# A change to a kernel

A Trainium2 kernel in raw Bass. Each change is traced through the code before it is run; then its result is given, and at the end why.

## The inputs

From the reference program:

~~~python
D_MODEL = 1024
BATCH = 1
SEQ = 256
DEPTH = 2
DEC_BATCH = 8
DEC_SEQ = 4
PAST_LEN = 2048
PAGE_SIZE = 128
N_EVEN = (DEPTH + 1) // 2
N_ODD = DEPTH // 2
SSD_HEAD_DIM = 64
SSD_WIDTH = D_MODEL
SSD_HEADS = SSD_WIDTH // SSD_HEAD_DIM
SSD_GROUPS = 2
SSD_STATE = 128
SSD_CONV = 4
SSD_CHUNK = 128
CONV_DIM = SSD_WIDTH + 2 * SSD_GROUPS * SSD_STATE
ATT_HEAD_DIM = 64
ATT_HEADS = D_MODEL // ATT_HEAD_DIM
ATT_KV_HEADS = 4
ATT_REP = ATT_HEADS // ATT_KV_HEADS
WINDOW = 128
Q_DIM = ATT_HEADS * ATT_HEAD_DIM
KV_DIM = ATT_KV_HEADS * ATT_HEAD_DIM
IN_DIM = SSD_WIDTH + CONV_DIM + SSD_HEADS + Q_DIM + 2 * KV_DIM
MIX_DIM = SSD_WIDTH + Q_DIM
RWKV_HEAD = 64
RWKV_HEADS = D_MODEL // RWKV_HEAD
DECAY_LORA = 64
ICLR_LORA = 64
GATE_LORA = 128
RWKV_GN_EPS = 64e-5
D_FF = 2816
N_EXPERTS = 8
TOP_K = 2
EXPERT_FF = 2816
RMS_EPS = 1e-6
NEG_INF = -1e30
kernel_name = 'hybrid_ssd_swa_rwkv7_moe_step'
~~~

The reference program's inputs, by name, type and shape:

~~~text
x_prompt: float32 [1, 256, 1024]
x_sample: float32 [8, 4, 1024]
state_ssm: float32 [1, 8, 16, 64, 128]
state_conv: float32 [1, 8, 3, 1536]
cache_swa_k: float32 [1, 8, 128, 4, 64]
cache_swa_v: float32 [1, 8, 128, 4, 64]
state_wkv: float32 [1, 8, 16, 64, 64]
state_shift: float32 [1, 8, 1024]
norm_mix: float32 [2, 1024]
norm_ffn: float32 [2, 1024]
w_in: float32 [1, 1024, 4112]
conv_w: float32 [1, 4, 1536]
conv_b: float32 [1, 1536]
dt_bias: float32 [1, 16]
a_log: float32 [1, 16]
d_skip: float32 [1, 16]
ssd_norm: float32 [1, 1024]
q_norm: float32 [1, 64]
k_norm: float32 [1, 64]
attn_sinks: float32 [1, 16]
w_out: float32 [1, 2048, 1024]
ffn_gate: float32 [1, 1024, 2816]
ffn_up: float32 [1, 1024, 2816]
ffn_down: float32 [1, 2816, 1024]
rwkv_mu: float32 [1, 6, 1024]
rwkv_w0: float32 [1, 1024]
rwkv_w1: float32 [1, 1024, 64]
rwkv_w2: float32 [1, 64, 1024]
rwkv_a0: float32 [1, 1024]
rwkv_a1: float32 [1, 1024, 64]
rwkv_a2: float32 [1, 64, 1024]
rwkv_g1: float32 [1, 1024, 128]
rwkv_g2: float32 [1, 128, 1024]
rwkv_kk: float32 [1, 1024]
rwkv_ka: float32 [1, 1024]
rwkv_rk: float32 [1, 16, 64]
rwkv_wr: float32 [1, 1024, 1024]
rwkv_wk: float32 [1, 1024, 1024]
rwkv_wv: float32 [1, 1024, 1024]
rwkv_wo: float32 [1, 1024, 1024]
rwkv_ln_w: float32 [1, 1024]
rwkv_ln_b: float32 [1, 1024]
moe_router: float32 [1, 1024, 8]
moe_gate: float32 [1, 8, 1024, 2816]
moe_up: float32 [1, 8, 1024, 2816]
moe_down: float32 [1, 8, 2816, 1024]
~~~

## The kernel

This version passes the check below. Parts that the changes do not touch are left out, as marked.

~~~python
import numpy as np
from contextlib import ExitStack
import concourse.bass as bass
from concourse import mybir
F32 = mybir.dt.float32
F32R = mybir.dt.float32r
U32 = mybir.dt.uint32
I32 = mybir.dt.int32
ALU = mybir.AluOpType
ACT = mybir.ActivationFunctionType
AX = mybir.AxisListType.X
P = 128
D = 1024
KT = D // P
TP = 256
DB, DL = 8, 4
TS = DB * DL
T = TP + TS
# ... lines 19 to 24 left out
NE = 8
EPS = 1e-6
GN_EPS = 64e-5
NEG = -1e30
# ... lines 29 to 34 stand in the diff
def const_table():
    cols, at = [], 0
    def put(name, a):
        nonlocal at
# ... lines 39 to 45 left out
    put("ident", np.eye(P))
# ... lines 47 to 64 left out
    put("iota", np.tile(np.arange(P), (P, 1)) * 1.0)
# ... lines 66 to 105 left out
def decoder_trunk(nc, a, out):
    with ExitStack() as ctx:
        def sb(name, n, dt=F32, parts=P):
            return ctx.enter_context(nc.sbuf_tensor(name, [parts, n], dt))
        sems = {}
        def sem(name):
            if name not in sems:
                sems[name] = ctx.enter_context(nc.semaphore(name))
            return sems[name]
# ... lines 115 to 121 left out
        ps = ctx.enter_context(nc.psum_tensor("ps", [P, 8, 512], F32))
        with nc.sbuf_tensor("ring", [P, RING * SLOT], F32) as ring, nc.sbuf_tensor("h", [P, KT * T], F32) as hb:
            ARENA = (nc.sbuf_bytes_remaining - 64) // 4
            with nc.sbuf_tensor("arena", [P, ARENA], F32) as ar:
                pass
        MS, GU = 4, 4096
        rest_ring, hsel_, rest_arena = sb("rest_ring", RING * SLOT, F32R), sb("hsel", KT * T, F32R), sb("rest_arena", SLOT, F32R)
        mhead_, actTm_ = sb("head", 2 * SLOT, F32R), sb("actT_split", 1024, F32R)
        moe = sb("moe", ARENA - 3 * SLOT - 1024)
        def C(name, rows=P):
            o, n = CONST_COLS[name]
            return cst[0:rows, o:o + n]
# ... lines 134 to 138 left out
        ident = C("ident")
# ... lines 140 to 149 left out
        def moe_area(n):
            o = pos[0]
            pos[0] += n
            assert pos[0] <= ARENA - 3 * SLOT - 1024, pos[0]
            return moe[:, o:o + n]
# ... lines 155 to 192 left out
        SA = eb_area[:, 0:512]
# ... lines 194 to 248 left out
        BK = A4f[0:64, 3072:4096]
        z1T, y1 = [tm1[i][:, 0:256].rearrange("p (k t) -> p k t", t=TS) for i in range(2)]
        pos[0] = 0
        mslot = [slot(2), slot(1), slot(0), ar[:, 0:SLOT]]
# ... lines 253 to 278 stand in the diff
            if part == "dn":
                return FC * j + c
            return (2 * FC + 2) * j + (2 * c + 2 if c else 0)
        const_dram, attn_dram = a["consts"], a["attn_masks"]
# ... lines 283 to 320 left out
        core = []
# ... lines 322 to 463 left out
        def _(sp):
# ... lines 465 to 471 left out
            def load_ffn_down(c):
# ... lines 473 to 475 left out
                sp.dma_start(ring[:, o + GU:o + SLOT], a["ffn_w"][c][:, GU:SLOT]).then_inc(sem(f"ffn_down_loaded{c % RING}"), 16)
            for n, (name, _, src, w) in enumerate(items):
                if n == 0:
                    continue
                if name.startswith("ffn") and int(name[3:]) >= RING:
                    c = int(name[3:])
                    emptied(sp, base[f"FU{c - RING}"] + 3)
                    sp.dma_start(slot(n, GU), src[:, 0:GU]).then_inc(sem(f"slot_loaded{n % RING}"), 16)
# ... lines 484 to 500 left out
                if name.startswith("ffn"):
                    sp.dma_start(slot(n, GU), src[:, 0:GU]).then_inc(sem(f"slot_loaded{n % RING}"), 16)
# ... lines 503 to 508 left out
            def load_part(j, e, c, part):
                s = c % MS
                o, n = (0, GU) if part == "gu" else (GU, SLOT - GU)
                sp.wait_ge(sem(f"{part}_slot_free{s}"), (uses[s] * j) + c // MS + 1)
# ... lines 513 to 523 left out
            def slot_freed():
                s = next(free_parts)
                sp.sem_inc(sem(f"gu_slot_free{s}"), 1)
                sp.sem_inc(sem(f"dn_slot_free{s}"), 1)
# ... lines 528 to 532 left out
            sp.wait_ge(sem("s_wkv_out"), 16)
            slot_freed()
            emptied(sp, base["N4"])
            slot_freed()
# ... lines 537 to 543 stand in the diff
                    load_expert(j, e)
            sp.wait_ge(sem("y_final"), 1)
            sp.dma_start(out["y"], xb[:, :]).then_inc(sem("y_stored"), 16)
            sp.wait_ge(sem("y_stored"), 16)
        @block.gpsimd
        def _(pool):
            def store(dst, src):
                pool.dma_start(dst, src).then_inc(sem("l0_stored"), 16)
            for n_, val in enumerate((EPS, HD * EPS, GN_EPS)):
# ... lines 553 to 603 left out
            for g in range(4):
                pool.wait_ge(sem("xt_ready"), 2 * g + 2)
                for lv in range(1, 6):
                    for q in range(2):
# ... lines 608 to 611 left out
                        nc.gpsimd.tensor_tensor(
                            Xl[:, 4 * q:4 * q + 4, :], Xt[g % 2][:, 4 * q:4 * q + 4, :],
                            C(f"lev{lv}").unsqueeze(1).broadcast_to([P, 4, P]), ALU.mult).then_inc(sem("xl_ready"), 1)
# ... lines 615 to 619 left out
            bmk = C("bmask", 64).unsqueeze(2).broadcast_to([64, DB, HD])
            for hd in range(NH):
                if hd >= 2:
                    full(pool, base[f"sS{hd - 2}"])
                nc.gpsimd.tensor_tensor(UVm[hd % 2], UV[:, hd * HD:(hd + 1) * HD].unsqueeze(1).broadcast_to([64, DB, HD]),
                                        bmk, ALU.mult).then_inc(sem("uvm_ready"), 1)
            pool.wait_ge(sem("swkv_ready"), NH)
            pool.dma_start(out["s_wkv"], W("wkv")).then_inc(sem("s_wkv_out"), 16)
            pool.wait_ge(sem("p_wkv_out"), 16)
            pool.wait_ge(sem("ssm0_out"), 16)
            pool.wait_ge(sem("ssm1_out"), 16)
# ... lines 631 to 636 stand in the diff
            n_act = [0]
            def link(ins):
                n_act[0] += 1
                ins.then_inc(sem("act_link"), 1)
                act.wait_ge(sem("act_link"), n_act[0])
            def squares(dst, src, need, name, n=KT):
                for k in range(n):
                    need(k)
                    A(dst[:, k, :], src[:, k, :], ACT.Square).then_inc(sem(name), 1)
            def root(g, dst, scale, eps):
                full(act, g)
                A(dst, bank(g)[:, 0:T], ACT.Sqrt, scale=scale, bias=eps).then_inc(freesem(g), 1)
            def inverse_roots(gs, dsts, scale, eps, signal):
                for g, dst in zip(gs, dsts):
                    full(act, g)
                    A(dst, bank(g)[:, 0:T], ACT.Ln, scale=scale, bias=eps).then_inc(freesem(g), 1)
                emptied(act, gs[-1])
                for dst in dsts:
                    A(dst, dst, ACT.Exp, scale=-0.5).then_inc(sem(signal), 1)
# ... lines 656 to 665 left out
            for t in range(KT):
                g = base["Z"] + t
                full(act, g)
                A(z[:, t, :], bank(g)[:, 0:T], ACT.Silu).then_inc(freesem(g), 1)
# ... lines 670 to 676 left out
            for t in range(CT):
# ... lines 678 to 682 left out
                A(pad[t % 4][:, 3:3 + TP], bank(g)[:, 0:TP], ACT.Copy).then_inc(sem("pad_half"), 1)
                act.wait_ge(sem("pad_half"), t + 1)
                A(pad[t % 4][:, 3 + TP:padw].rearrange("p (b n) -> p b n", n=7)[:, :, 3:7],
                  bank(g)[:, TP:T].rearrange("p (b l) -> p b l", l=DL), ACT.Copy).then_inc(freesem(g), 1)
                emptied(act, g)
                act.sem_inc(sem("pad_ready"), 1)
# ... lines 689 to 693 left out
            for t in range(12):
                g = base["Q"] + t
                full(act, g)
                dst = qT[:, t, :] if t < 8 else kT[:, t - 8, :]
                A(dst, bank(g)[:, 0:T], ACT.Copy).then_inc(sem("qk_raw"), 1)
                A(qksq[:, t, :], bank(g)[:, 0:T], ACT.Square).then_inc(freesem(g), 1)
            for c, (t0, n) in enumerate(TOK):
                g = base["V"] + c
                full(act, g)
                A(vtok[0:n, c, :], bank(g)[0:n, 0:256], ACT.Copy).then_inc(freesem(g), 1)
# ... lines 704 to 712 left out
            A(TM[0:TS, 2, :], tmv[0:TS, 2, :], ACT.Copy).then_inc(freesem(g), 1)
            g = base["BT"]
            full(act, g)
            A(Btok[:, 0:2, :], bank(g)[:, :].rearrange("p (c n) -> p c n", c=2), ACT.Copy).then_inc(freesem(g), 1)
            full(act, g + 1)
            A(Btok[0:TS, 2, :], bank(g + 1)[0:TS, 0:256], ACT.Copy).then_inc(freesem(g + 1), 1)
            for gg in range(2):
                g = base["H1"] + gg
                full(act, g)
                A(H1T[:, gg * 512:(gg + 1) * 512], bank(g), ACT.Copy).then_inc(freesem(g), 1)
            g = base["ES"]
            full(act, g)
            A(abq[0], bank(g), ACT.Copy).then_inc(sem("ab_ready"), 1)
# ... lines 726 to 750 left out
            for j in range(4):
# ... lines 752 to 758 left out
                for u in ((0,), (1,), (2, 3), ())[j]:
                    n = P if u < 2 else TS
                    dst = (SA if u < 2 else SBn).rearrange("p (n r l) -> p n r l", r=2, l=DL)[:, :, u % 2, :]
# ... lines 762 to 817 left out
                    A(actT[n % 4][0], prod[n % 4], ACT.Copy).then_inc(sem("act_head"), 1)
            squares(sq3, x, lambda k: emptied(act, base[f"FD{FC - 1}"] + k), "sq_ready")
            inverse_roots([base["N3"]], [rs[0]], 1.0 / D, eps_cols[EPS], "rs_ready")
            for nm, fn, dst, bias in (("w", ACT.Tanh, sw, "w0"), ("a", ACT.Copy, aT, "a0"), ("g", ACT.Sigmoid, gT, None)):
# ... lines 822 to 827 left out
                for t in range(KT):
                    g = base["R" + nm] + t
                    full(act, g)
                    if bias:
                        A(dst[:, t, :], bank(g)[:, 0:T], ACT.Sigmoid, bias=v(bias, t)).then_inc(freesem(g), 1)
                    else:
                        A(dst[:, t, :], bank(g)[:, 0:T], ACT.Copy).then_inc(freesem(g), 1)
            for t in range(KT):
                g = base["Rk"] + t
                full(act, g)
                A(k1[:, t, :], bank(g)[:, 0:T], ACT.Copy).then_inc(freesem(g), 1)
            for t in range(KT):
# ... lines 840 to 843 left out
                A(rT[:, t, :], bank(g)[:, 0:T], ACT.Copy).then_inc(freesem(g), 1)
            for t in range(KT):
                root(base["KN"] + t, vT[:, t, :], 1.0, 0.0)
            for t in range(KT):
# ... lines 848 to 850 left out
                A(vT[:, t, :], bank(g)[:, 0:T], ACT.Copy).then_inc(freesem(g), 1)
# ... lines 852 to 861 left out
            def out_of(g, dst, src, fn=ACT.Copy):
                full(act, g)
                A(dst, src, fn).then_inc(freesem(g), 1)
            act.wait_ge(sem("tilde_ready"), KT)
            act.wait_ge(sem("pinv_ready"), KT)
            for name, which in core:
                g = base[(name, *which)]
                if name == "VT":
                    c, u = which
                    dst = (v1, b1, k1t)[u // 2]
# ... lines 872 to 886 left out
                elif name == "sZY":
# ... lines 888 to 890 left out
                    A(y1.rearrange("p k (b l) -> p (k b) l", l=DL), zy[:, :, 1, :], ACT.Copy).then_inc(freesem(g), 1)
                elif name == "sVT":
# ... lines 893 to 895 left out
                    if n < 2:
                        A(v1s[:, o], bank(g)[0:TS, :], ACT.Copy)
                        A(UV[TS:64, o], bank(g)[0:TS, :], ACT.Copy).then_inc(freesem(g), 1)
                    else:
                        r = 0 if n < 4 else TS
                        A(BK[r:r + TS, o], bank(g)[0:TS, :], ACT.Copy).then_inc(freesem(g), 1)
# ... lines 902 to 911 left out
                              1.0 / HD, eps_cols[GN_EPS], "gn_rs")
            squares(xi[0], x, lambda k: emptied(act, base[f"WR{k}"]), "sq_ready")
            inverse_roots([base["N4"]], [rs[0]], 1.0 / D, eps_cols[EPS], "rs_ready")
            for n in range(6):
# ... lines 916 to 927 stand in the diff
                if part == "dn" and c >= 2:
                    act.wait_ge(sem(f"dn_slot_free{(c - 2) % MS}"), uses[(c - 2) % MS] * j + (c - 2) // MS + 2)
                for i in pieces:
                    w = piece_width(c, part)
                    o = i * w + (GU if part == "dn" else 0)
# ... lines 933 to 948 stand in the diff
                heads(j, 1, "gu", range(2))
                for c in range(FC + 1):
# ... lines 951 to 970 stand in the diff
            rows_out(njobs)
        @block.vector
        def _(dve):
            V = nc.vector
            n_dve = [0]
            def link(ins):
                n_dve[0] += 1
                ins.then_inc(sem("dve_link"), 1)
                dve.wait_ge(sem("dve_link"), n_dve[0])
            n_norm = [0]
            def norm(g, wname, signal, n, tile_signal=None):
# ... lines 982 to 984 left out
                for k in range(KT):
                    last = V.scalar_tensor_tensor(h[:, k, :], x[:, k, :], v(wname, k), rs[0], ALU.mult, ALU.mult)
                    if tile_signal:
                        last.then_inc(sem(tile_signal), 1)
                if tile_signal:
                    return
                last.then_inc(sem(signal), 1)
# ... lines 992 to 1012 left out
            V.tensor_scalar(dtt[0], bank(g)[0:16, 0:T], v("dtb", 0, 0, 16), None, ALU.add).then_inc(freesem(g), 1)
# ... lines 1014 to 1035 left out
            V.tensor_tensor(dtt[4][:, TP:T].rearrange("p (b l) -> p b l", l=DL), asm[:, :, 3:4].broadcast_to([16, DB, DL]),
                            asm, ALU.subtract).then_inc(sem("wend_arg"), 1)
# ... lines 1038 to 1117 left out
            for gg in range(2):
                g = base["FP"] + gg
                hv = H1T[:, gg * 512:(gg + 1) * 512]
# ... lines 1121 to 1142 left out
            def att_scores(j):
# ... lines 1144 to 1149 left out
                for u in range(4):
                    nk = 128 * (u // 2 + 1)
                    area_ = PP[s][:, 0:512] if u < 2 else PP[s][:, 512:1536]
                    dst = area_.rearrange("p (n r k) -> p n r k", n=2, r=2)[:, :, u % 2, :]
# ... lines 1154 to 1249 left out
                    dve.wait_ge(sem("act_head"), n + 1)
                    V.tensor_tensor(actT[n % 4][1], prod[n % 4], actT[n % 4][0].bitcast(F32), ALU.subtract)\
                        .then_inc(sem("act_split"), 1)
# ... lines 1253 to 1281 left out
                V.tensor_scalar(h[:, t, :], k1[:, t, :], v("kk", t), None, ALU.mult).then_inc(sem("kk_raw"), 1)
# ... lines 1283 to 1323 left out
            for name, which in core:
# ... lines 1325 to 1343 left out
                elif name == "A":
                    gg, p_ = which
                    for q in range(2):
                        full(dve, g + q)
                        V.tensor_tensor(A3[gg % 2][:, 2 * p_ + q, :, :].rearrange("p a t -> p (a t)"), bank(g + q)[:, 0:384],
                                        C("m4")[:, 128:512], ALU.mult).then_inc(freesem(g + q), 1)
                elif name == "LM":
# ... lines 1351 to 1357 left out
                    V.tensor_tensor(mq, mq, bank(g).rearrange("p (h t) -> p h t", t=P), ALU.add).then_inc(freesem(g), 1)
                elif name == "QS":
# ... lines 1360 to 1370 left out
                    for par in range(2):
                        pr = slice(64 * par, 64 * par + 64)
                        dst = new[pr] if c and cc else Sd[pr, ks, par, :]
# ... lines 1374 to 1377 left out
                elif name == "sA":
                    for n in range(4):
                        full(dve, g + n)
                        V.tensor_tensor(A4f[0:TS, 0:2048].rearrange("p (i r m) -> p i r m", i=8, r=2)[:, 4 * (n // 2):4 * (n // 2) + 4, n % 2, :],
                                        bank(g + n)[0:TS, :].rearrange("p (h m) -> p h m", h=4),
                                        C("m4s", TS).unsqueeze(1).broadcast_to([TS, 4, 4 * TS]), ALU.mult).then_inc(freesem(g + n), 1)
                elif name == "sX":
                    for par in range(2):
                        full(dve, g + par)
                        V.tensor_tensor(Xt2[:, par:NH:2, :], bank(g + par)[0:TS, 0:256].rearrange("p (h t) -> p h t", t=TS),
                                        C("lows", TS).unsqueeze(1).broadcast_to([TS, 8, TS]), ALU.mult).then_inc(freesem(g + par), 1)
# ... lines 1389 to 1395 left out
                elif name == "sM":
# ... lines 1397 to 1400 left out
                    V.tensor_tensor(M2, M2, bc16("ident"), ALU.add)
                    V.tensor_tensor(Mt2, Mt2, bc16("ident"), ALU.add).then_inc(sem("m2_ready"), 1)
                    dve.wait_ge(sem("m2_ready"), 1)
                elif name == "sL" and which == (1,):
                    full(dve, g)
                    V.tensor_tensor(M2, M2, bank(g)[0:TS, :].rearrange("p (h t) -> p h t", t=TS), ALU.add).then_inc(freesem(g), 1)
# ... lines 1407 to 1417 left out
            for t in range(KT):
# ... lines 1419 to 1423 left out
                dve.sem_inc(sem("y_centred"), 1)
            for t in range(KT):
                dve.wait_ge(sem("gn_rs"), t + 1)
                link(V.scalar_tensor_tensor(yT[:, t, :], yT[:, t, :], v("lnw", t), xi[1][:, t, :], ALU.mult, ALU.mult))
                link(V.scalar_tensor_tensor(yT[:, t, :], yT[:, t, :], v("lnb", t), rT[:, t, :], ALU.add, ALU.add))
                V.tensor_tensor(yT[:, t, :], yT[:, t, :], gT[:, t, :], ALU.mult).then_inc(sem("yg_ready"), 1)
            for m in range(KT):
                residual(base[f"WR{m}"], m)
                for hd in (2 * m, 2 * m + 1):
                    g = base[f"sS{hd}"]
                    r0 = 64 * (hd % 2)
                    full(dve, g)
                    sv = wk[r0:r0 + 64, hd // 2]
                    V.tensor_tensor(sv, sv, bank(g)[r0:r0 + 64, :].rearrange("p (b v) -> p b v", b=DB), ALU.add).then_inc(freesem(g), 1)
                    emptied(dve, g)
                    dve.sem_inc(sem("swkv_ready"), 1)
# ... lines 1440 to 1445 stand in the diff
            lv3 = bank(g)[:, 0:24].rearrange("p (c e) -> p c e", c=3)
            V.tensor_copy(lg[:, 0:2, :], lv3[:, 0:2, :])
            V.tensor_copy(lg[0:TS, 2, :], lv3[0:TS, 2, :]).then_inc(freesem(g), 1)
            emptied(dve, g)
            io8 = C("iota")[:, 0:NE]
            for c, (t0, n) in enumerate(TOK):
                link(V.max(mx[0:n, c, :], lg[0:n, c, :]))
                link(V.max_index(ixu[0:n, c, :], mx[0:n, c, :], lg[0:n, c, :]))
                V.tensor_tensor(gt[0:n, c, 0:1], mx[0:n, c, 1:2], mx[0:n, c, 0:1], ALU.subtract)
                link(V.tensor_copy(ixf[0:n, c, :], ixu[0:n, c, :]))
                V.tensor_scalar(oh1[0:n, c, :], io8[0:n], ixf[0:n, c, 0:1], None, ALU.is_equal)
                link(V.tensor_scalar(oh2[0:n, c, :], io8[0:n], ixf[0:n, c, 1:2], None, ALU.is_equal))
                ins = V.tensor_tensor(selm[0:n, c, :], oh1[0:n, c, :], oh2[0:n, c, :], ALU.add)
            ins.then_inc(sem("gate_arg"), 1)
            dve.wait_ge(sem("gate_exp"), 1)
            for c, (t0, n) in enumerate(TOK):
                link(V.tensor_scalar(gt[0:n, c, 2:3], gt[0:n, c, 1:2], 1.0, None, ALU.add))
# ... lines 1463 to 1465 left out
                link(V.scalar_tensor_tensor(comb[0:n, c, :], oh2[0:n, c, :], gt[0:n, c, 3:4], comb[0:n, c, :], ALU.mult, ALU.add))
# ... lines 1467 to 1469 left out
            for c, (t0, n) in enumerate(TOK):
                link(V.scalar_tensor_tensor(rank[0:n, c, :], rv[0:n, c, :], 1000.0, selm[0:n, c, :], ALU.add, ALU.mult))
                link(V.tensor_scalar(rank[0:n, c, :], rank[0:n, c, :], -1000.0, None, ALU.add))
                V.tensor_copy(rankJ[0:n, c, 0:NE], rank[0:n, c, :])
# ... lines 1474 to 1507 stand in the diff
                V.tensor_copy(cur[:, 1, 0:2], combJ[:, 0:2, bass.ds(j, 1)].rearrange("p c a -> p (c a)"))
# ... lines 1509 to 1516 stand in the diff
                s, w = c % MS, piece_width(c, part)
                for i in pieces:
                    o = i * w + (GU if part == "dn" else 0)
                    dve.wait_ge(sem(f"{part}_head"), pieces_to(j, c, part) + i + 1)
                    V.tensor_tensor(mrest[s][:, o:o + w], mslot[s][:, o:o + w], mhead[c % 2][:, o:o + w].bitcast(F32),
                                    ALU.subtract).then_inc(sem(f"{part}_split"), 1)
# ... lines 1523 to 1537 stand in the diff
            with dve.Fori(0, njobs) as j:
                rests(j, 0, "gu", range(4))
# ... lines 1540 to 1562 stand in the diff
                    if c >= FC - 1:
                        token_rests(j + 1, c - FC + 1)
            add_scattered(njobs)
            dve.wait_ge(sem("scattered"), KT * njobs + KT + 1)
            dve.sem_inc(sem("y_final"), 1)
        @block.tensor
        def _(pe):
# ... lines 1570 to 1573 left out
            def mm(o, l, r, start=True, stop=True, skip=False):
                return nc.tensor.matmul(o, l, r, start=start, stop=stop, skip_group_check=skip)
            def done(ins, g):
                ins.then_inc(fullsem(g), 1)
            def colsum(g, name, src, sems_, n0, ntiles=KT, t0=0):
# ... lines 1579 to 1627 left out
                ins = nc.tensor.transpose(b[0:n, c * 96:(c + 1) * 96], SC[0:96, t0:t0 + n], C("ident")[0:96, 0:96])
# ... lines 1629 to 1638 left out
            for u in range(2):
                g = base["BT"] + u
                b = take(g)
                for c in ((0, 1) if u == 0 else (2,)):
                    t0, n = TOK[c]
# ... lines 1644 to 1748 left out
                        ins = nc.tensor.transpose(b[:, w * 160 + 128:w * 160 + 160], SBn[:, jj * P:(jj + 1) * P], C("ident")[0:TS, 0:TS])
# ... lines 1750 to 1843 left out
            for c in range(FC + 1):
                if c < FC:
                    pe.wait_ge(sem("ffn_gu_split"), 2 * c + 2)
                    o0, h0 = (where[f"ffn{c}"] % RING) * SLOT, (c % 2) * SLOT
                    wh, wr = (t.rearrange("p (k s n) -> p s k n", s=2, k=KT) for t in
                              (mhead_[:, h0:h0 + GU], rest_ring[:, o0:o0 + GU]))
                    for u in range(2):
                        us = slice(u * P, (u + 1) * P)
# ... lines 1852 to 1861 left out
                if c:
                    cd = c - 1
                    pe.wait_ge(sem("ffn_dn_split"), cd + 1)
                    pe.wait_ge(sem("act_split"), 2 * cd + 2)
                    o0, h0 = (where[f"ffn{cd}"] % RING) * SLOT + GU, (cd % 2) * SLOT + GU
                    wh, wr = (t.rearrange("p (u n) -> p u n", u=2) for t in
                              (mhead_[:, h0:h0 + SLOT - GU], rest_ring[:, o0:o0 + SLOT - GU]))
                    for m in range(KT):
# ... lines 1870 to 1872 left out
                        for u in range(2):
                            ah, an = actT[(2 * cd + u) % 4]
# ... lines 1875 to 1914 left out
            def token_major(g, c, n):
                t0, rows = TOK[c]
                src, hf = (vT, aT, k1)[n // 2], n % 2
# ... lines 1918 to 1922 left out
            for name, which in core:
                g = base[(name, *which)]
                if name == "X":
                    c, hh = divmod(which[0], 2)
                    t0 = c * P
# ... lines 1928 to 1935 left out
                elif name == "A":
                    gg, p_ = which
                    c, hh = divmod(gg, 2)
                    t0, i = c * P, 4 * hh + p_
# ... lines 1940 to 1976 left out
                elif name in ("QZ", "QU", "QY", "QS"):
# ... lines 1978 to 2007 left out
                    elif name == "QY":
# ... lines 2009 to 2015 left out
                        for n, i, r0, ho in heads:
                            ins = mm(by[r0:r0 + 64, (i % 4) * 64:(i % 4 + 1) * 64], Us[tr, n * HD:(n + 1) * HD], A_[tr, n, 0, tr],
                                     False, True, skip=True)
                    else:
# ... lines 2020 to 2022 left out
                        for n, i, r0, ho in heads:
                            ins = mm(bs[r0:r0 + 64, (i % 4) * 64:(i % 4 + 1) * 64], b1[tr, ho:ho + HD], Us[tr, n * HD:(n + 1) * HD],
                                     False, True, skip=True)
# ... lines 2026 to 2069 left out
                elif name == "sZ":
# ... lines 2071 to 2074 left out
                    for hh in range(2):
# ... lines 2076 to 2078 left out
                        for hd in range(8 * hh, 8 * hh + 8):
                            ins = mm(b[0:TS, (hd % 8) * HD:(hd % 8 + 1) * HD], A4s[:, hd, 2, :], v1s[:, hd * HD:(hd + 1) * HD],
                                     False, True, skip=True)
                        done(ins, g + hh)
                elif name == "sU":
                    for hh in range(2):
                        emptied(pe, base["sZ",] + hh)
                        b = take(g + hh)
                        for n in range(8):
                            hd = 8 * hh + n
# ... lines 2089 to 2111 left out
            for m in range(KT):
# ... lines 2113 to 2124 left out
                for hd in (2 * m, 2 * m + 1):
                    g = base[f"sS{hd}"]
                    r0 = 64 * (hd % 2)
                    pe.wait_ge(sem("uvm_ready"), hd + 1)
# ... lines 2129 to 2150 left out
            for c, (t0, n) in enumerate(TOK):
                for c2 in range(c + 1):
                    l = C("strict")[0:n, 0:n] if c2 == c else C("ones")[:, 0:n]
                    mm(b[0:n, c * NE:(c + 1) * NE], l, selm[0:TOK[c2][1], c2, :], c2 == 0, c2 == c)
            for c, (t0, n) in enumerate(TOK):
                ins = mm(b[:, 24:32], C("ones")[0:n, :], selm[0:n, c, :], c == 0, c == 2)
            done(ins, g)
            emptied(pe, base["RK"])
# ... lines 2159 to 2172 stand in the diff
                for m in range(KT):
# ... lines 2174 to 2182 stand in the diff
                def up(c):
# ... lines 2184 to 2210 stand in the diff
                    for u in range(2):
                        us = slice(u * P, (u + 1) * P)
# ... lines 2213 to 2235 stand in the diff
                        gather(j + 1, c - FC + 1)
            pe.wait_ge(sem("wt_ready"), njobs)
            scatter(njobs)
def kernel(**inp):
# ... lines 2240 to 2302 left out
    ins, given = {}, {}
    for n, w in arrays.items():
        given[f"in_{n}"] = np.ascontiguousarray(w)
        ins[n] = nc.dram_tensor(f"in_{n}", w.shape, F32, kind="ExternalInput").ap()
# ... lines 2307 to 2324 left out
~~~

## The check

Each version is built for the chip and then run in the instruction-level simulator with its race detector on. The run must end, and the outputs must be finite and agree with the reference within bounds. A version can fail by a data race, a semaphore race, a deadlock, NaN or inf, wrong values, a read of memory that it has not written, or a refusal by the build. The simulator fills memory that was never written with NaN and refuses most reads of bytes that still belong to an earlier tile. The race detector takes semaphore waits and drains, with what follows from them, as order. Queue order serves between TensorE's matmuls and transposes, except in the row-tile case below; on another engine it does not order a compute instruction's write after an earlier compute instruction's read, whatever the distance. It also counts as data races, when nothing orders them, two engines on one PSUM bank and 32-partition quadrant, reads included; two matmuls from different row tiles of one tiling mode into one bank and quadrant; and two Pool instructions in which different Q7 cores both read or both write the same 16 partitions, the cores being counted from each operand's start partition. A wait on an engine's compute instruction covers its earlier compute instructions. Most reads of SBUF or PSUM bytes last written under another tensor's name are refused, padding included.

## Change 1, to the kernel above

~~~diff
--- before.py
+++ after.py
@@ -29,6 +29,7 @@
 RING = 3
 SLOT = 6144
 FC = FF // 256
+CAP = 96
 C_DECAY = float(np.exp(-0.5))
 TOK = [(0, 128), (128, 128), (256, 32)]
 CONST_COLS = {}
@@ -253,26 +254,31 @@
         mrest = [rest_ring[:, i * SLOT:(i + 1) * SLOT] for i in (2, 1, 0)] + [rest_arena[:, :]]
         mhead = [mhead_[:, i * SLOT:(i + 1) * SLOT] for i in range(2)]
         htok = moe_area(3 * D).rearrange("p (c n) -> p c n", c=3)
-        hsel = [hsel_[:, i * 1024:(i + 1) * 1024].rearrange("p (k c) -> p k c", k=KT) for i in range(2)]
+        hsel = hsel_[:, 0:KT * 2 * CAP].rearrange("p (k c) -> p k c", k=KT)
         ysb = moe_area(D)
-        Sel = moe_area(3 * P).rearrange("p (c n) -> p c n", c=3)
+        Sel = moe_area(3 * CAP).rearrange("p (c n) -> p c n", c=3)
         Wsel = moe_area(3 * P).rearrange("p (c n) -> p c n", c=3)
         Wt = moe_area(T)
-        sgm = moe_area(256)
-        actm = [moe_area(256) for _ in range(2)]
+        gus = moe_area(4 * CAP).rearrange("p (u a n) -> p u a n", u=2, a=2)
+        gua = hb[:, KT * 2 * CAP:KT * 2 * CAP + 4 * CAP].rearrange("p (u a n) -> p u a n", u=2, a=2)
+        sgm, actm = [moe_area(2 * CAP).rearrange("p (u n) -> p u n", u=2) for _ in range(2)]
         actTm = [[actTm_[:, (2 * i + u) * 256:(2 * i + u + 1) * 256] for u in range(2)] for i in range(2)]
+        act_pad = actTm_[:, :].rearrange("p (i n) -> p i n", n=P)[:, :, CAP:P]
         lg, mx, ixf, oh1, oh2, comb, selm, rank = [moe_area(24).rearrange("p (c e) -> p c e", c=3) for _ in range(8)]
         ixu = moe_area(24).bitcast(U32).rearrange("p (c e) -> p c e", c=3)
         gt = moe_area(12).rearrange("p (c e) -> p c e", c=3)
-        NJ = NE + 4
+        NX = 5
+        NJ = NE + NX
         rankJ, combJ = [moe_area(3 * (NJ + 1)).rearrange("p (c j) -> p c j", c=3) for _ in range(2)]
         flags, posn, erow = [moe_area(16) for _ in range(3)]
-        ohx, tmpx = [moe_area(64).rearrange("p (x i) -> p x i", x=4) for _ in range(2)]
+        ohx, tmpx = [moe_area(16 * NX).rearrange("p (x i) -> p x i", x=NX) for _ in range(2)]
         comb2, rank2 = [moe_area(48).rearrange("p (c a e) -> p c a e", c=3, a=2) for _ in range(2)]
         cntm = moe_area(8)
         cur = moe_area(6).rearrange("p (a c) -> p a c", a=2)
         jobf = moe_area(8)
         jobi = moe_area(8).bitcast(I32)
+        def gate_up(c):
+            return ps[:, 2 * (c % 2):2 * (c % 2) + 2, 0:4 * CAP].rearrange("p u (a s n) -> p u a s n", a=2, s=2)
         def piece_width(c, part):
             return 1024 if part == "gu" and c == 0 else 2048
         def pieces_to(j, c, part):
@@ -537,7 +543,7 @@
             with sp.Fori(0, NE) as j:
                 load_expert(j, j)
             sp.wait_ge(sem("jobs_ready"), 1)
-            njobs = sp.value_load(jobi[0:1, 4:5], min_val=NE, max_val=NJ)
+            njobs = sp.value_load(jobi[0:1, NX:NX + 1], min_val=NE, max_val=NJ)
             with sp.If(njobs > NE):
                 with sp.Fori(NE, njobs) as j:
                     e = sp.value_load(jobi[0:1, bass.ds(j - NE, 1)], min_val=0, max_val=NE - 1)
@@ -631,6 +637,13 @@
             pool.wait_ge(sem("s_wkv_out"), 16)
             pool.wait_ge(sem("shift_stored"), 16)
             pool.wait_ge(sem("l0_stored"), 16 * 7)
+            pool.wait_ge(sem("jobs_ready"), 1)
+            njobs = pool.value_load(jobi[0:1, NX:NX + 1], min_val=NE, max_val=NJ)
+            with pool.Fori(0, njobs) as j:
+                for c in range(FC):
+                    pool.wait_ge(sem("dn_head"), FC * j + c + 1)
+                    nc.gpsimd.tensor_tensor(mrest[c % MS][:, GU:SLOT], mslot[c % MS][:, GU:SLOT],
+                                            mhead[c % 2][:, GU:SLOT].bitcast(F32), ALU.subtract).then_inc(sem("dn_split"), 1)
         @block.scalar
         def _(act):
             A = nc.scalar.activation
@@ -916,12 +929,14 @@
                 c, hf = divmod(n, 2)
                 g = base["HT"] + n
                 full(act, g)
+                if n == 4:
+                    act.wait_ge(sem("htok_cleared"), 1)
                 A(htok[0:TOK[c][1], c, hf * 512:(hf + 1) * 512], bank(g)[0:TOK[c][1], :], ACT.Copy).then_inc(freesem(g), 1)
             act.wait_ge(sem("gate_arg"), 1)
             A(gt[:, 0:2, 1:2], gt[:, 0:2, 0:1], ACT.Exp)
             A(gt[0:TS, 2, 1:2], gt[0:TS, 2, 0:1], ACT.Exp).then_inc(sem("gate_exp"), 1)
             act.wait_ge(sem("jobs_ready"), 1)
-            njobs = act.value_load(jobi[0:1, 4:5], min_val=NE, max_val=NJ)
+            njobs = act.value_load(jobi[0:1, NX:NX + 1], min_val=NE, max_val=NJ)
             def heads(j, c, part, pieces):
                 s = c % MS
                 act.wait_ge(sem(f"{part}_loaded{s}"), 16 * (uses[s] * j + c // MS + 1))
@@ -933,16 +948,16 @@
                     A(mhead[c % 2][:, o:o + w], mslot[s][:, o:o + w], ACT.Copy).then_inc(sem(f"{part}_head"), 1)
             def token_heads(j, u):
                 act.wait_ge(sem("gather_full"), 2 * j + 1 + u)
-                A(hsel[0][:, 4 * u:4 * u + 4, :], ps[:, 5 + u, :].rearrange("p (k c) -> p k c", k=4), ACT.Copy)\
+                A(hsel[:, 4 * u:4 * u + 4, 0:CAP], ps[:, 6 + u, 0:4 * CAP].rearrange("p (k c) -> p k c", k=4), ACT.Copy)\
                     .then_inc(sem("hsel_head"), 1)
             def rows_out(j):
                 act.wait_ge(sem(f"dn_slot_free{(FC - 1) % MS}"), uses[(FC - 1) % MS] * j + 1)
-                A(ysb[:, 0:512], ps[:, 3, :], ACT.Copy)
-                A(ysb[:, 512:1024], ps[:, 4, :], ACT.Copy).then_inc(sem("y_out"), 1)
+                A(ysb[:, 0:512], ps[:, 4, :], ACT.Copy)
+                A(ysb[:, 512:1024], ps[:, 5, :], ACT.Copy).then_inc(sem("y_out"), 1)
             act.wait_ge(sem("rows_cleared"), 1)
             token_heads(0, 0)
             with act.Fori(0, njobs) as j:
-                A(jobf[:, 6:7], jobf[:, 5:6], ACT.Silu)
+                A(jobf[:, 7:8], jobf[:, 6:7], ACT.Silu)
                 token_heads(j, 1)
                 heads(j, 0, "gu", range(4))
                 rows_out(j)
@@ -951,20 +966,21 @@
                     if c < FC:
                         act.wait_ge(sem("gu_full"), FC * j + c + 1)
                         act.sem_inc(sem(f"gu_slot_free{c % MS}"), 1)
-                        act.wait_ge(sem("gu_free"), FC * j + c + 2)
-                        A(sgm, ps[:, c % 2, 0:256], ACT.Silu).then_inc(sem("silu_ready"), 1)
+                        A(gua, gate_up(c)[:, :, :, 0, :], ACT.Copy).then_inc(sem("gu_half"), 1)
                     if c + 2 < FC:
                         heads(j, c + 2, "gu", range(0, 1))
-                    if c == 0:
+                    if c < FC:
+                        act.wait_ge(sem("gu_free"), FC * j + c + 3)
+                        A(sgm, gus[:, :, 0, :], ACT.Silu).then_inc(sem("silu_ready"), 1)
+                    if c == 1:
                         act.wait_ge(sem("wt_full"), j + 1)
                         A(Wt, ps[:, 7, 0:T], ACT.Copy).then_inc(sem("wt_ready"), 1)
-                    if c:
-                        act.wait_ge(sem("tr_full"), FC * j + c)
-                        A(actTm[(c - 1) % 2][0], ps[:, 2, 0:256], ACT.Copy).then_inc(sem("tr_head"), 1)
                     if c + 2 < FC:
                         heads(j, c + 2, "gu", range(1, 2))
                     if c < FC:
                         heads(j, c, "dn", range(1))
+                        act.wait_ge(sem("act_ready"), FC * j + c + 1)
+                        A(actTm[c % 2][0].rearrange("p (u n) -> p u n", u=2)[:, :, 0:CAP], actm, ACT.Copy).then_inc(sem("act_head"), 1)
                     if c == FC - 1:
                         token_heads(j + 1, 0)
             token_heads(njobs, 1)
@@ -1440,6 +1456,7 @@
             emptied(dve, base["WR7"])
             dve.wait_ge(sem("shift_stored"), 16)
             dve.wait_ge(sem("p_wkv_out"), 16)
+            V.memset(htok[:, 2, :], 0.0).then_inc(sem("htok_cleared"), 1)
             norm(base["N4"], "nf1", "h_ready", 3)
             g = base["RL"]
             full(dve, g)
@@ -1474,34 +1491,34 @@
                 V.tensor_copy(combJ[0:n, c, 0:NE], comb[0:n, c, :])
             V.tensor_copy(cntm, bank(g)[:, 24:32]).then_inc(freesem(g), 1)
             emptied(dve, g)
-            V.tensor_scalar(flags[:, 0:8], cntm, 128.0, None, ALU.is_gt)
+            V.tensor_scalar(flags[:, 0:8], cntm, float(CAP), None, ALU.is_gt)
             V.tensor_copy(erow[:, 0:8], io8)
             V.tensor_copy(erow[:, 8:16], io8)
-            link(V.tensor_scalar(flags[:, 8:16], cntm, 256.0, None, ALU.is_gt))
+            link(V.tensor_scalar(flags[:, 8:16], cntm, 2.0 * CAP, None, ALU.is_gt))
             link(V.tensor_tensor_scan(posn, C("ones")[:, 0:16], flags, 0.0, ALU.mult, ALU.add))
-            V.tensor_scalar(jobf[:, 4:5], posn[:, 15:16], float(NE), None, ALU.add)
-            V.tensor_tensor(ohx, posn.unsqueeze(1).broadcast_to([P, 4, 16]),
-                            C("iota")[:, 1:5].unsqueeze(2).broadcast_to([P, 4, 16]), ALU.is_equal)
+            V.tensor_scalar(jobf[:, NX:NX + 1], posn[:, 15:16], float(NE), None, ALU.add)
+            V.tensor_tensor(ohx, posn.unsqueeze(1).broadcast_to([P, NX, 16]),
+                            C("iota")[:, 1:NX + 1].unsqueeze(2).broadcast_to([P, NX, 16]), ALU.is_equal)
             for c, (t0, n) in enumerate(TOK):
                 for p_ in range(2):
                     V.tensor_copy(comb2[0:n, c, p_, :], comb[0:n, c, :])
-                    ins = V.tensor_scalar(rank2[0:n, c, p_, :], rank[0:n, c, :], -128.0 * (p_ + 1), None, ALU.add)
+                    ins = V.tensor_scalar(rank2[0:n, c, p_, :], rank[0:n, c, :], -float(CAP) * (p_ + 1), None, ALU.add)
             link(ins)
-            link(V.tensor_tensor(ohx, ohx, flags.unsqueeze(1).broadcast_to([P, 4, 16]), ALU.mult))
-            link(V.tensor_tensor(tmpx, ohx, erow.unsqueeze(1).broadcast_to([P, 4, 16]), ALU.mult))
-            link(V.reduce_sum(jobf[:, 0:4], tmpx, AX))
+            link(V.tensor_tensor(ohx, ohx, flags.unsqueeze(1).broadcast_to([P, NX, 16]), ALU.mult))
+            link(V.tensor_tensor(tmpx, ohx, erow.unsqueeze(1).broadcast_to([P, NX, 16]), ALU.mult))
+            link(V.reduce_sum(jobf[:, 0:NX], tmpx, AX))
             for c, (t0, n) in enumerate(TOK):
                 for values, dst in ((comb2, combJ), (rank2, rankJ)):
-                    row = values[0:n, c, :, :].rearrange("p a e -> p (a e)").unsqueeze(1).broadcast_to([n, 4, 16])
+                    row = values[0:n, c, :, :].rearrange("p a e -> p (a e)").unsqueeze(1).broadcast_to([n, NX, 16])
                     link(V.tensor_tensor(tmpx[0:n], ohx[0:n], row, ALU.mult))
-                    link(V.reduce_sum(dst[0:n, c, NE:NE + 4], tmpx[0:n], AX))
+                    link(V.reduce_sum(dst[0:n, c, NE:NJ], tmpx[0:n], AX))
             for t in (rankJ, combJ):
                 V.memset(t[:, :, NJ:NJ + 1], -1000.0)
-            V.tensor_copy(jobi[:, 0:5], jobf[:, 0:5]).then_inc(sem("jobs_ready"), 1)
+            V.tensor_copy(jobi[:, 0:NX + 1], jobf[:, 0:NX + 1]).then_inc(sem("jobs_ready"), 1)
             dve.wait_ge(sem("jobs_ready"), 1)
             dve.sem_inc(sem("gu_free"), 2)
             dve.sem_inc(sem("scattered"), 1)
-            njobs = dve.value_load(jobi[0:1, 4:5], min_val=NE, max_val=NJ)
+            njobs = dve.value_load(jobi[0:1, NX:NX + 1], min_val=NE, max_val=NJ)
             def select(j):
                 V.tensor_copy(cur[:, 0, 0:2], rankJ[:, 0:2, bass.ds(j, 1)].rearrange("p c a -> p (c a)"))
                 V.tensor_copy(cur[0:TS, 0, 2:3], rankJ[0:TS, 2, bass.ds(j, 1)])
@@ -1509,8 +1526,8 @@
                 V.tensor_copy(cur[0:TS, 1, 2:3], combJ[0:TS, 2, bass.ds(j, 1)]).then_inc(sem("cur_ready"), 1)
                 dve.wait_ge(sem("cur_ready"), j + 1)
                 for c, (t0, n) in enumerate(TOK):
-                    V.tensor_scalar(Sel[0:n, c, :], C("iota")[0:n], cur[0:n, 0, c:c + 1], None, ALU.is_equal)
-                    ins = V.tensor_scalar(Wsel[0:n, c, :], C("iota")[0:n], cur[0:n, 0, c:c + 1], cur[0:n, 1, c:c + 1],
+                    V.tensor_scalar(Sel[0:n, c, :], C("iota")[0:n, 0:CAP], cur[0:n, 0, c:c + 1], None, ALU.is_equal)
+                    ins = V.tensor_scalar(Wsel[0:n, c, 0:CAP], C("iota")[0:n, 0:CAP], cur[0:n, 0, c:c + 1], cur[0:n, 1, c:c + 1],
                                           ALU.is_equal, ALU.mult)
                 ins.then_inc(sem("sel_ready"), 1)
             def rests(j, c, part, pieces):
@@ -1523,15 +1540,19 @@
             def token_rests(j, u):
                 dve.wait_ge(sem("hsel_head"), 2 * j + 1 + u)
                 hv = slice(4 * u, 4 * u + 4)
-                V.tensor_tensor(hsel[1][:, hv, :], ps[:, 5 + u, :].rearrange("p (k c) -> p k c", k=4),
-                                hsel[0][:, hv, :].bitcast(F32), ALU.subtract).then_inc(sem("gather_out"), 1)
+                V.tensor_tensor(hsel[:, hv, CAP:2 * CAP], ps[:, 6 + u, 0:4 * CAP].rearrange("p (k c) -> p k c", k=4),
+                                hsel[:, hv, 0:CAP].bitcast(F32), ALU.subtract).then_inc(sem("gather_out"), 1)
             def add_scattered(j):
                 for m in range(KT):
                     dve.wait_ge(sem("scatter_full"), KT * j + m + 1)
-                    V.tensor_tensor(x[:, m, :], x[:, m, :], ps[:, 5 + m % 3, 0:T], ALU.add).then_inc(sem("scattered"), 1)
-            V.memset(ps[:, 3:5, :], 0.0)
-            V.memset(jobf[:, 5:6], 0.0)
+                    V.tensor_tensor(x[:, m, :], x[:, m, :], ps[:, 6 + m % 2, 0:T], ALU.add).then_inc(sem("scattered"), 1)
+            V.memset(ps[:, 4:6, :], 0.0)
+            V.memset(jobf[:, 6:7], 0.0)
+            V.memset(act_pad.bitcast(F32), 0.0)
+            V.memset(Wsel, 0.0)
+            V.memset(Sel[:, 2, :], 0.0)
             V.memset(Wt, 0.0).then_inc(sem("rows_cleared"), 1)
+            dve.wait_ge(sem("rows_cleared"), 1)
             select(0)
             token_rests(0, 0)
             token_rests(0, 1)
@@ -1540,23 +1561,22 @@
                 rests(j, 1, "gu", range(0, 1))
                 for c in range(FC + 1):
                     if c < FC:
-                        dve.wait_ge(sem("silu_ready"), FC * j + c + 1)
-                        if c >= 2:
-                            dve.wait_ge(sem("tr_full"), FC * j + c - 1)
-                        V.tensor_tensor(actm[c % 2], sgm, ps[:, c % 2, 256:512], ALU.mult).then_inc(sem("gu_free"), 1)
+                        dve.wait_ge(sem("gu_half"), FC * j + c + 1)
+                        V.tensor_tensor(gus, gua, gate_up(c)[:, :, :, 1, :], ALU.add).then_inc(sem("gu_free"), 1)
                     if c == 0:
                         add_scattered(j)
                         rests(j, 1, "gu", range(1, 2))
-                    if c:
-                        rests(j, c - 1, "dn", range(1))
                     if c + 2 < FC:
                         rests(j, c + 2, "gu", range(0, 1))
-                    if c:
-                        dve.wait_ge(sem("tr_head"), FC * j + c)
-                        hd = actTm[(c - 1) % 2]
-                        V.tensor_tensor(hd[1], ps[:, 2, 0:256], hd[0].bitcast(F32), ALU.subtract).then_inc(sem("tr_free"), 1)
+                    if c < FC:
+                        dve.wait_ge(sem("silu_ready"), FC * j + c + 1)
+                        V.tensor_tensor(actm, sgm, gus[:, :, 1, :], ALU.mult).then_inc(sem("act_ready"), 1)
                     if c + 2 < FC:
                         rests(j, c + 2, "gu", range(1, 2))
+                    if c < FC:
+                        dve.wait_ge(sem("act_head"), FC * j + c + 1)
+                        hd = [t.rearrange("p (u n) -> p u n", u=2)[:, :, 0:CAP] for t in actTm[c % 2]]
+                        V.tensor_tensor(hd[1], actm, hd[0].bitcast(F32), ALU.subtract).then_inc(sem("act_split"), 1)
                     if c == FC // 2:
                         dve.wait_ge(sem("wt_ready"), j + 1)
                         select(j + 1)
@@ -2159,14 +2179,14 @@
             for u in range(6):
                 emptied(pe, base["HT"] + u)
             pe.wait_ge(sem("jobs_ready"), 1)
-            njobs = pe.value_load(jobi[0:1, 4:5], min_val=NE, max_val=NJ)
+            njobs = pe.value_load(jobi[0:1, NX:NX + 1], min_val=NE, max_val=NJ)
             def gather(j, u):
                 if u == 0:
                     pe.wait_ge(sem("sel_ready"), j + 1)
                 for k in range(4):
                     for c, (t0, n) in enumerate(TOK):
                         kk = 4 * u + k
-                        ins = mm(ps[:, 5 + u, k * P:(k + 1) * P], htok[0:n, c, kk * P:(kk + 1) * P], Sel[0:n, c, :],
+                        ins = mm(ps[:, 6 + u, k * CAP:(k + 1) * CAP], htok[:, c, kk * P:(kk + 1) * P], Sel[:, c, :],
                                  c == 0, c == 2)
                 ins.then_inc(sem("gather_full"), 1)
             def scatter(j):
@@ -2174,9 +2194,9 @@
                     if m == 0:
                         pe.wait_ge(sem("y_out"), j + 1)
                         pe.wait_ge(sem("gather_out"), 2 * j + 2)
-                    if m >= 3:
-                        pe.wait_ge(sem("scattered"), KT * j + m - 1)
-                    mm(ps[:, 5 + m % 3, 0:T], ysb[:, m * P:(m + 1) * P], Wt).then_inc(sem("scatter_full"), 1)
+                    if m >= 2:
+                        pe.wait_ge(sem("scattered"), KT * j + m)
+                    mm(ps[:, 6 + m % 2, 0:T], ysb[:, m * P:(m + 1) * P], Wt).then_inc(sem("scatter_full"), 1)
             gather(0, 0)
             gather(0, 1)
             with pe.Fori(0, njobs) as j:
@@ -2184,27 +2204,22 @@
                     s = c % MS
                     pe.wait_ge(sem("gu_free"), FC * j + c + 1)
                     wh, wr = (t[:, 0:GU].rearrange("p (k n) -> p k n", k=KT) for t in (mhead[c % 2], mrest[s]))
-                    hh, hr = hsel
                     for k in range(KT):
                         per = piece_width(c, "gu") // 512
                         if k % per == 0:
                             pe.wait_ge(sem("gu_split"), pieces_to(j, c, "gu") + k // per + 1)
                         if c == 0 and k % 4 == 0:
                             pe.wait_ge(sem("gather_out"), 2 * j + k // 4 + 1)
-                        mm(ps[:, c % 2, :], hh[:, k, :], wh[:, k, :], k == 0, False)
-                        mm(ps[:, c % 2, :], hh[:, k, :], wr[:, k, :], False, False)
-                        ins = mm(ps[:, c % 2, :], hr[:, k, :], wh[:, k, :], False, k == KT - 1)
+                        for u in range(2):
+                            for a_ in range(2):
+                                wo_ = slice(a_ * 256 + u * P, a_ * 256 + (u + 1) * P)
+                                o = ps[:, 2 * (c % 2) + u, 2 * CAP * a_:2 * CAP * (a_ + 1)]
+                                mm(o, wh[:, k, wo_], hsel[:, k, :], k == 0 and a_ == 0, False, skip=True)
+                                ins = mm(o[:, 0:CAP], wr[:, k, wo_], hsel[:, k, 0:CAP], False, k == KT - 1, skip=True)
                     ins.then_inc(sem("gu_full"), 1)
-                def turn(c):
-                    pe.wait_ge(sem("gu_free"), FC * j + c + 3)
-                    if c >= 1:
-                        pe.wait_ge(sem("tr_free"), FC * j + c)
-                    for u in range(2):
-                        ins = nc.tensor.transpose(ps[:, 2, u * P:(u + 1) * P], actm[c % 2][:, u * P:(u + 1) * P], ident)
-                    ins.then_inc(sem("tr_full"), 1)
                 def down(c):
                     s = c % MS
-                    pe.wait_ge(sem("tr_free"), FC * j + c + 1)
+                    pe.wait_ge(sem("act_split"), FC * j + c + 1)
                     pe.wait_ge(sem("dn_split"), FC * j + c + 1)
                     wh, wr = (t[:, GU:SLOT].rearrange("p (u n) -> p u n", u=2) for t in (mhead[c % 2], mrest[s]))
                     ah, an = actTm[c % 2]
@@ -2213,23 +2228,22 @@
                         first, last = c == 0 and u == 0, c == FC - 1 and u == 1
                         for hf in range(2):
                             cols_ = slice(hf * 512, (hf + 1) * 512)
-                            mm(ps[:, 3 + hf, :], ah[:, us], wh[:, u, cols_], first, False)
-                            mm(ps[:, 3 + hf, :], ah[:, us], wr[:, u, cols_], False, False)
-                            ins = mm(ps[:, 3 + hf, :], an[:, us], wh[:, u, cols_], False, last)
+                            mm(ps[:, 4 + hf, :], ah[:, us], wh[:, u, cols_], first, False)
+                            mm(ps[:, 4 + hf, :], ah[:, us], wr[:, u, cols_], False, False)
+                            ins = mm(ps[:, 4 + hf, :], an[:, us], wh[:, u, cols_], False, last)
                     ins.then_inc(sem(f"dn_slot_free{s}"), 1)
                 for c in range(FC + 2):
                     if c < FC:
                         up(c)
                     if c == 0:
                         scatter(j)
-                        pe.wait_ge(sem("scattered"), KT * j + 7)
-                        for i, (t0, n) in enumerate(TOK):
-                            ins = nc.tensor.transpose(ps[:, 7, t0:t0 + n], Wsel[0:n, i, :], C("ident")[0:n, 0:n])
+                    if c == 1:
+                        pe.wait_ge(sem("scattered"), KT * j + KT + 1)
+                        for i in range(3):
+                            ins = nc.tensor.transpose(ps[:, 7, i * P:(i + 1) * P], Wsel[:, i, :], ident)
                         ins.then_inc(sem("wt_full"), 1)
                     if c >= 2:
                         down(c - 2)
-                    if 1 <= c <= FC:
-                        turn(c - 1)
                     if c == FC - 1:
                         pe.wait_ge(sem("scattered"), KT * j + KT + 1)
                     if FC - 1 <= c <= FC:
~~~

### Trace

1. Hunks in order.
 - CAP = 96 is added.
 - hsel becomes one view [P, 8, 192] of hsel_. Sel is 3×96, Wsel stays 3×128. gus is new. gua sits on hb columns 1536..1919. sgm and actm are [P,2,96]. act_pad views actTm_ columns 96..127 of each 128 block. NX = 5, NJ = 13. gate_up(c) views banks 2(c%2) and 2(c%2)+1.
 - SP, ACT, DVE, PE and now Pool load njobs from jobi[5].
 - Pool takes over the dn rests: waits dn_head, increments dn_split.
 - ACT: an htok_cleared wait; gather banks 6, 7; row banks 4, 5; gua copy (gu_half); Silu from gus; actTm heads (act_head).
 - DVE: htok memset, CAP thresholds, memsets of act_pad, Wsel and Sel; gus add, actm multiply, act_split.
 - PE: gather, scatter, up with weights stationary, turn removed, Wt transposes moved to c==1.

2. Widths. hsel uses 8·192 = 1536 of KT·T = 2304 columns. gua uses hb 1536..1919. hb is the tensor "h" [P, 2304], but it was allocated in a `with`, next to ring and arena, and hsel_ = sb("hsel", KT*T, F32R) takes its bytes afterwards. Question: does gua on hb collide with hsel_, or break the name rule? Equal sizes and order (ring/rest_ring, h/hsel, arena) put hb column n on hsel_ column n. hsel_ columns 1536..1919 are not in the hsel view, so the bytes are disjoint. gua is written and read under "h": ACT writes A(gua,...), DVE reads gua. norm also uses h under hb. The bytes of gua are last written under h. Disjoint.

3. Old h readers versus gua. The norm output h is read by PE transposes HT into htok and by the router. gua's first write follows gu_full, which comes from PE after its HT group, and PE runs `emptied(pe, base["HT"] + u)` first. PE's earlier reads of h complete before gu_full. Closed. The same order covers hsel's first write: it waits gather_full, issued after those waits.

4. Gate/up geometry. For bank 2(c%2)+u, a_ selects columns 192a..192a+191, with s = 0 the head tokens and s = 1 the rest tokens. wh·[hh|hr] fills 192 columns; wr·hh adds into the first 96. gate_up rearranges 4·CAP = 384 as (a s n), a=2, s=2, n=96: right. gua[p,u,a,n] takes s=0 and gus adds s=1. Then gus[:,:,0,:] is gate, gus[:,:,1,:] is up. wo_ = a·256 + u·128 agrees with the old product's gate 0:256, up 256:512. `rearrange("p u (a s n) -> p u a s n")` gives 5 dims; indexing s leaves p,u,a,n: 4 dims, an AP of partition + 3. u step is 512, a step 192, n 1. Legal on both engines.

5. Written bits. start is True at k==0 and a_==0, once per bank u, before any other write to that bank in the chunk. For a_=1, k=0 the bits were cleared by the first matmul of that bank, so it overwrites. The wr matmul of a_=0 at k=0 accumulates onto columns set by the head matmul. The Trainium skill's PSUM page allows `first_mm` only on the first matmul issued in a bank × quadrant with disjoint columns; the loop matches. Previous contents of the bank were read before (step 6). stop is True only on last wr matmuls, with skip=True. fp32r matmul with moving 192 or 96 columns: within bank.

6. gu_free. DVE gives 2 initially; each chunk increments 1 after reading gate_up(c) from PSUM. PE up(c) waits FC·j+c+1. For c=2, j=0, the wait is 3: chunk 0's add is done, which itself waited gu_half, so ACT's read too. Banks 0,1 free. ACT Silu waits FC·j+c+3: chunk c's add done (2+c+1). Correct. ACT and DVE on the same bank: DVE waits gu_half c before reading. Good. gu_half carries FC·j+c+1; one increment per c. Good.

7. gua/gus reuse. ACT writes gua(c+1) after gu_full(c+1). WAR against DVE's read of gua(c): ACT has waited gu_free FC·j+c+3 before its Silu(c). Closed. DVE writes gus(c+1) after gu_half(c+1); ACT's Silu read of gus(c): DVE waited silu_ready(c) before actm(c). Closed. DVE reads gus(c) in the multiply and then writes gus(c+1) on the same engine: a write after an earlier read, which needs a wait. Between them DVE waits act_head(c), which ACT gives after act_ready(c), which covers the multiply. Closed. ACT writes sgm(c+1) after gu_free(c+1) = DVE's add(c+1), after which the earlier multiply is covered. ACT also waited act_ready(c). actm(c+1) is written by DVE against ACT's read of actm(c): act_head(c) wait. Against DVE's own read of actm(c) in the subtract (act_split): then actm(c+1) written on DVE. Is there a wait covering the subtract? Between: waits gu_half(c+1), then silu_ready(c+1). silu_ready(c+1) follows gu_free(c+1), incremented by DVE's add(c+1), which comes after the subtract(c) in DVE program order; a wait on an engine's compute instruction covers its earlier compute instructions. So DVE's wait on silu_ready(c+1) follows from add(c+1) completing. Closed.

8. actTm. ACT writes actTm[c%2][0] while PE down(c-2) may read it. For c=2: ACT waits before are heads(c,"dn") with `act.wait_ge(sem(f"dn_slot_free{(c - 2) % MS}"), ... + 2)` for c>=2, which down(c-2) increments. So ACT is ordered; DVE's subtract follows act_head. For c=0, j≥1: previous job's down(9) and down(10) with FC = 11. ACT's rows_out(j) waits dn_slot_free of chunk 10. That count: uses·j+1 with initial slot_freed increment of 1 — closed. Job parity: j+1, c=0 uses actTm[0], last by chunk 10. Covered.

9. act_sem name reuse. act_head and act_split are already used by the layer-0 FFN: `act.wait..."act_head"` there ACT increments `sem("act_head")` per n, DVE waits n+1, and `sem("act_split")` is incremented, PE waits 2·cd+2. FFN has FC=11 chunks, 2 per chunk: n + 1 goes to 22. Since `sem(name)` returns the same semaphore per name, act_head stands at 22 and act_split at 22 when the MoE starts. The new code waits `act_head >= FC*j + c + 1`, for j=0 from 1 to 11: already met.

10. Is there a reset between? Printed lines show no clear; the sem dictionary hands out one object per name within decoder_trunk. Do other FFN names collide? "ffn_gu_split" is prefixed, the MoE's "gu_split" is not; act_head/act_split in FFN are unprefixed: `A(actT[n % 4][0], prod[n % 4], ACT.Copy).then_inc(sem("act_head"), 1)` and `.then_inc(sem("act_split"), 1)`. n indexes both u and chunk: PE waits `2 * cd + 2`, up to 22. So the MoE waits at j=0 (≤11) and j=1 (≤22) are all satisfied by old increments.

11. Consequence. At j=0, c=0: DVE waits act_head ≥ 1, passes at 22; its subtract reads actTm[0][0] while ACT's Copy writes it, unordered. PE down(0) waits act_split ≥ 1, passes, and its order on the subtract's writes is lost; dn_split orders only the weight rests. Another line ordering DVE's subtract after ACT's copy? ACT's copy waits act_ready from DVE's multiply; between that multiply and the subtract nothing returns to DVE except rests on gu_head(c+2) piece 1, issued by ACT before the act_head copy. So none.

12. Remaining places, briefly. Pool's dn rests are SBUF only and every core works on its own partitions; mrest reuse goes through dn_head and dn_slot_free. Banks 6,7 for gather: scatter's m>=2 wait `KT*j+m` with the initial 1 means add m-2 is done: right. Wt transposes in bank 7 wait KT·j+9, all adds done. act_pad, Wsel, Sel rows 32..127 and htok rows are zeroed. The pad reaches PE through DVE's later counts.

13. Weighing. The unordered pair of ACT's copy into actTm and DVE's subtract exists on every schedule at job 0, since the semaphore already holds 22. A race detector would name the memory access; the wait being met by different increments is a semaphore matter only if unordered increments could meet it, and here the old ones are long settled. A data race is forecast ahead of wrong values.

Verdict before the run: it fails with a data race (chance of passing: 6 in 100).

### Result

The version failed with a data race.

~~~text
RaceCondition: Single-core race (core 0)
READ(moe) without proper synchronization with prior op WRITE(moe) which is DVE instruction #1013, but this READ is only synchronized with DVE instructions through #1008.
Prior Instruction I-4547 : DVE TensorTensor wait:S[silu_ready]>=R[DVE_tmp_4500] out=[dt.float32@moe_set+5632:[[6664, 128], [1, 192]]] in=[dt.float32@moe_set+5440:[[6664, 128], [1, 192]], dt.float32@moe_set+5152:[[6664, 128], [192, 2], [1, 96]]] op=AluOpType.mult  update:S[act_ready]++1
Current Instruction I-4553 : DVE TensorTensor wait:S[act_head]>=R[DVE_tmp_4500] out=[dt.float32r@actT_split_set+256:[[1024, 128], [128, 2], [1, 96]]] in=[dt.float32@moe_set+5632:[[6664, 128], [1, 192]], dt.float32@actT_split_set:[[1024, 128], [128, 2], [1, 96]]] op=AluOpType.subtract  update:S[act_split]++1
~~~

## Trying a fix

Steps 9 to 11 found that the FFN's increments leave `act_head` at 22; so I-4553's wait passes early and its read of `actm` lacks order after I-4547, DVE #1013. `act_split` has the same slip. Both MoE handshakes need semaphores of their own, starting at 0.

~~~diff
--- before.py
+++ after.py
@@ -981,5 +981,5 @@
                         heads(j, c, "dn", range(1))
                         act.wait_ge(sem("act_ready"), FC * j + c + 1)
-                        A(actTm[c % 2][0].rearrange("p (u n) -> p u n", u=2)[:, :, 0:CAP], actm, ACT.Copy).then_inc(sem("act_head"), 1)
+                        A(actTm[c % 2][0].rearrange("p (u n) -> p u n", u=2)[:, :, 0:CAP], actm, ACT.Copy).then_inc(sem("actm_head"), 1)
                     if c == FC - 1:
                         token_heads(j + 1, 0)
@@ -1575,7 +1575,7 @@
                         rests(j, c + 2, "gu", range(1, 2))
                     if c < FC:
-                        dve.wait_ge(sem("act_head"), FC * j + c + 1)
+                        dve.wait_ge(sem("actm_head"), FC * j + c + 1)
                         hd = [t.rearrange("p (u n) -> p u n", u=2)[:, :, 0:CAP] for t in actTm[c % 2]]
-                        V.tensor_tensor(hd[1], actm, hd[0].bitcast(F32), ALU.subtract).then_inc(sem("act_split"), 1)
+                        V.tensor_tensor(hd[1], actm, hd[0].bitcast(F32), ALU.subtract).then_inc(sem("actm_split"), 1)
                     if c == FC // 2:
                         dve.wait_ge(sem("wt_ready"), j + 1)
@@ -2220,5 +2220,5 @@
                 def down(c):
                     s = c % MS
-                    pe.wait_ge(sem("act_split"), FC * j + c + 1)
+                    pe.wait_ge(sem("actm_split"), FC * j + c + 1)
                     pe.wait_ge(sem("dn_split"), FC * j + c + 1)
                     wh, wr = (t[:, GU:SLOT].rearrange("p (u n) -> p u n", u=2) for t in (mhead[c % 2], mrest[s]))
~~~

With both counts starting at 0, `FC * j + c + 1` names this chunk's copy and subtract. The copy follows `act_ready`, so the DVE read is ordered after the multiply, and `down` follows the subtract. No printed wait forms a cycle. The new risks are two more semaphores, a clash of `act_ready` or `gu_half` with a left-out line, and a later fault that the early stop hid. These weigh less than the closed order. Chance of passing: 84 in 100.

The patched version passed the check.

The run confirms that MoE counts starting at zero close the race; the patched version was not run on a chip. The patch cures the fault: `actm_head` and `actm_split` restore the order that the change intended and add no wait. It gives up no part of the change. No run tested the two renames apart, so that `actm_split` was needed rests on the code.

## Why change 1 failed

`sem(name)` returns one semaphore per name, so a wait for a count includes every earlier increment under that name. Before the change these lines used `tr_full`, `tr_head` and `tr_free`, and DVE waited for `tr_head` before its subtract.

A chip could give wrong values: nothing held DVE's subtract until ACT had written `actTm`, and the Trainium skill's big-picture page calls unsynced concurrent access a real hazard. For the reported pair, its VectorE page says that the DRAIN does not make a same-engine read-after-write safe, although one intervening DVE op removes the staleness; `rests` supplies one up to c = 8.

The trace in hindsight. The forecast was right. Steps 9 to 11 decided it. Step 11 followed the early waits to ACT's copy into `actTm` against DVE's subtract; the message names another pair, DVE's multiply and subtract on `actm`, with the same cause.

Step 7 is false: "Between them DVE waits act_head(c), which ACT gives after act_ready(c), which covers the multiply. Closed." The surplus of 22 lets that wait pass before the copy, so it does not cover that chunk's multiply. The pair on `gus` is still ordered: DVE's add for chunk c+1 waits for `gu_half`, and ACT's `gua` copy for that chunk comes after its wait on `act_ready` for chunk c. The same step's "actm(c+1) is written by DVE against ACT's read of actm(c): act_head(c) wait." is false for the same reason; DVE's wait on `silu_ready` for chunk c+1 orders that pair, since ACT's Silu there comes after its copy of chunk c.

Step 8 is false in "DVE's subtract follows act_head": with that surplus it need not follow its chunk's copy.

The `act_ready` claims in steps 7 and 11 rest on left-out lines, since no printed line shows whether layer 0 increments that name. The patched version keeps the name and passed, which speaks against a surplus there.

To carry over. When a change adds semaphores fetched by name, search the whole kernel for earlier increments of each name, and take a fresh name or start the new waits from that count. Then recheck same-engine orders that ran through another engine's signal.
